# A change to a kernel

A Trainium2 kernel in Tile. Each change is traced through the code before it is run; then its result is given, and at the end why.

## The inputs

From the reference program:

~~~python
D_MODEL = 2048
BATCH = 1
SEQ = 256
DEPTH = 2
N_MIXERS = 2
N_MLA_LAYERS = (DEPTH + N_MIXERS - 1) // N_MIXERS
N_DIL_LAYERS = DEPTH // N_MIXERS
ROPE_THETA = 500000.0
NORM_EPS = 1e-6
ATTN_BLOCK = 128
MLA_HEADS = 16
MLA_Q_RANK = 512
MLA_KV_RANK = 512
MLA_NOPE = 128
MLA_ROPE = 64
MLA_V = 128
DIL_GROUPS = ((128, 1), (512, 4), (2048, 16))
DIL_HEADS = 16
DIL_HEAD_DIM = 128
DIL_ROT = DIL_HEAD_DIM // 4
FFN_HIDDEN = 5632
CONV_WIDTH = 3
kernel_name = "hybrid_mla_dilated_convffn"
_drawn_inputs = setup_inputs
def setup_inputs(seed: int = 0) -> dict:
    key = jax.random.key(seed)
    ks = iter(jax.random.split(key, 32))
    def w(shape, fan_in):
        return jax.random.normal(next(ks), shape, jnp.float32) * fan_in ** -0.5
    def gain(shape):
        return 1.0 + 0.01 * jax.random.normal(next(ks), shape, jnp.float32)
    NA, ND = N_MLA_LAYERS, N_DIL_LAYERS
    G = len(DIL_GROUPS)
    return {
        "x": jax.random.normal(next(ks), (BATCH, SEQ, D_MODEL), jnp.float32),
        "positions": jnp.broadcast_to(jnp.arange(SEQ, dtype=jnp.int32), (BATCH, SEQ)),
        "attn_norm": gain((DEPTH, D_MODEL)),
        "ffn_norm": gain((DEPTH, D_MODEL)),
        "final_norm": gain((D_MODEL,)),
        "mla_wq_a": w((NA, D_MODEL, MLA_Q_RANK), D_MODEL),
        "mla_q_norm": gain((NA, MLA_Q_RANK)),
        "mla_wq_b": w((NA, MLA_Q_RANK, MLA_HEADS * (MLA_NOPE + MLA_ROPE)), MLA_Q_RANK),
        "mla_wkv_a": w((NA, D_MODEL, MLA_KV_RANK + MLA_ROPE), D_MODEL),
        "mla_kv_norm": gain((NA, MLA_KV_RANK)),
        "mla_wkv_b": w((NA, MLA_KV_RANK, MLA_HEADS * (MLA_NOPE + MLA_V)), MLA_KV_RANK),
        "mla_wo": w((NA, MLA_HEADS * MLA_V, D_MODEL), MLA_HEADS * MLA_V),
        "dil_w_in": w((ND, D_MODEL, G * 3 * DIL_HEADS * DIL_HEAD_DIM), D_MODEL),
        "dil_wo": w((ND, DIL_HEADS * DIL_HEAD_DIM, D_MODEL), DIL_HEADS * DIL_HEAD_DIM),
        "ffn_w_up": w((DEPTH, D_MODEL, 2 * FFN_HIDDEN), D_MODEL),
        "ffn_conv_w": w((DEPTH, CONV_WIDTH, 2 * FFN_HIDDEN), CONV_WIDTH),
        "ffn_conv_b": 0.01 * jax.random.normal(next(ks), (DEPTH, 2 * FFN_HIDDEN), jnp.float32),
        "ffn_w_down": w((DEPTH, FFN_HIDDEN, D_MODEL), FFN_HIDDEN),
    }
def setup_inputs(seed=0):
    import zlib
    import numpy as np
    out = dict(_drawn_inputs(seed))
    spreads = {}
    factors = {'attn_norm': 8.0,
     'ffn_norm': 5.429,
     'final_norm': 5.878,
     'mla_q_norm': 8.0,
     'mla_kv_norm': 8.0,
     'ffn_conv_b': 5.536}
    for name, (base, spread) in spreads.items():
        noise = np.random.default_rng([zlib.crc32(name.encode()), seed]).standard_normal(out[name].shape)
        drawn = base * np.exp(spread * noise) if base else spread * noise
        out[name] = __import__('jax').numpy.asarray(drawn.astype(out[name].dtype))
    for name, factor in factors.items():
        out[name] = (out[name] * factor).astype(out[name].dtype)
    return out
~~~

## The kernel

This version passes the check below. Parts that the changes do not touch are left out, as marked.

~~~python
from contextlib import ExitStack
import numpy as np
import concourse.bass as bass
import concourse.tile as tile
from concourse import mybir
from concourse.bass import ts
F32 = mybir.dt.float32
F32R = mybir.dt.float32r
BF16 = mybir.dt.bfloat16
I32 = mybir.dt.int32
AF = mybir.ActivationFunctionType
ALU = mybir.AluOpType
PSUM = bass.MemoryType.PSUM
P = 128
T = 256
D = 2048
KC = D // P
EPS = 1e-6
THETA = 500000.0
RANK = 512
RC = RANK // P
HEADS = 16
WS = 1024
NG = 3
GROUPS = ((128, 1), (512, 4), (2048, 16))
FFN = 5632
FB = FFN // P
SEGS = ((0, 11), (11, 22), (22, 33), (33, 44))
HALF = 4 * P
AHEAD = 7
SEVEN = (15, 25, 35)
SINGLES = ((0, 1, 2, 3, 4, 5, 6, 11, 12, 13, 14), tuple(range(19, 25)), tuple(range(29, 35)), tuple(range(39, 44)))
FIRST = 12
PERIODS = ((0, 11, 12, 16, (20, 21, 22)), (11, 22, 23, 27, (31, 32, 33)), (22, 33, 34, 39, (38, 43)))
RATES = (0.85, 0.4, 0.6)
NEG = -1.0e30
G_ATTN, G_FFN, G_FIN, G_Q, G_KV, G_END = 0, 2 * KC, 4 * KC, 5 * KC, 5 * KC + RC, 5 * KC + 2 * RC
M_DIL = P + T
SWAP16 = [(i + 16) % 32 for i in range(32)]
def trunk_kernel(tc, x_d, pos_d, gain_d, conv_d, const_d, mask_d, wqa_d, wkva_d, wqb_d, wkvb_d, wo_d,
                 win_d, dwo_d, wup_d, wdn_d, out_d):
    nc = tc.nc
    with ExitStack() as ctx:
        const = ctx.enter_context(tc.tile_pool(name="const", bufs=1))
        resid = ctx.enter_context(tc.tile_pool(name="resid", bufs=1))
        wsp = ctx.enter_context(tc.tile_pool(name="wsp", bufs=5))
        act = ctx.enter_context(tc.tile_pool(name="act", bufs=16))
        tab = ctx.enter_context(tc.tile_pool(name="tab", bufs=1))
        work = ctx.enter_context(tc.tile_pool(name="work", bufs=4))
        small = ctx.enter_context(tc.tile_pool(name="small", bufs=4))
        hbm = ctx.enter_context(tc.tile_pool(name="hbm", bufs=1, space=bass.MemoryType.DRAM))
        pp = ctx.enter_context(tc.tile_pool(name="pp", bufs=4, space=PSUM))
        pss = ctx.enter_context(tc.tile_pool(name="pss", bufs=2, space=PSUM))
        pst = ctx.enter_context(tc.tile_pool(name="pst", bufs=1, space=PSUM))
        pso = ctx.enter_context(tc.tile_pool(name="pso", bufs=1, space=PSUM))
        ring = {}
        def load(src, n, tok=0):
            some_ahead()
            wide = ring["wide"]
            w = []
            for a in range(0, n, wide):
                m = min(n - a, wide)
                t = ring["pool"].tile([P, wide], F32, name="w", tag="w")
                nc.sync.dma_start(t[:, :m], src[:, a:a + m])
                w += [t[:, c:c + min(m - c, WS)] for c in range(0, m, WS)]
            parts = []
            for i, w in enumerate(w):
                m = w.shape[-1]
                wh = wsp.tile([P, WS], F32R, name="wh", tag="wh")
                wl = wsp.tile([P, WS], F32R, name="wl", tag="wl")
                if i * WS < tok:
                    state["split"] = nc.scalar.activation(wh[:, :m], w, AF.Copy)
                    nc.vector.tensor_sub(wl[:, :m], w, wh[:, :m].bitcast(F32))
                else:
                    for h, t in enumerate((wh, wl)):
                        src2 = w[:, h * WS // 2:(h + 1) * WS // 2].rearrange("p (k c) -> p k c", c=T)
                        t4 = t.rearrange("p (k s c) -> p k s c", s=2, c=T)
                        nc.scalar.activation(t4[:, :, 0, :], src2, AF.Copy)
                        nc.vector.tensor_sub(t4[:, :, 1, :], src2, t4[:, :, 0, :].bitcast(F32))
                parts.append((wh, wl))
            return parts
        def mm3(ps, ah, al, bh, bl, first, last):
            nc.tensor.matmul(ps, al, bh, start=first, stop=False)
            nc.tensor.matmul(ps, ah, bh, start=False, stop=False)
            nc.tensor.matmul(ps, ah, bl, start=False, stop=last)
        state = {"run": 0}
        def runs():
            state["run"] = 1 - state["run"]
            return (1 - state["run"], state["run"])
        def seeded(chunk, pool=pp, name="pp"):
            ps = pool.tile([P, 512], F32, name=name, tag=name)
            dst = ps.rearrange("p (s e a) -> p s e a", s=2, e=2)
            nc.scalar.activation(dst, chunk.unsqueeze(1).to_broadcast([P, 2, 2, P]), AF.Copy, scale=0.5)
            return ps
        def proj(w, xs, n, since=0, upto=None, ps=None, onto=False):
            if ps is None:
                ps = pp.tile([P, 512], F32, name="pp", tag="pp")
            ks = range(since, upto or n)
            order = runs()
            if since == 0:
                state["own", id(ps)] = None if onto else order[0]
            own = state["own", id(ps)]
            for i in order:
                for k in ks:
                    w_k = w[k * P // WS][i][:, k * P % WS:k * P % WS + P]
                    nc.tensor.matmul(ps[:, i * T:], w_k, xs[k][:, :(2 - i) * T], start=(k == 0 and i == own),
                                     stop=(k == n - 1), skip_group_check=(i != own))
            return ps
        def load_tok2(srcs, q):
            some_ahead()
            w = ring["pool"].tile([P, D], F32, name="w", tag="w")
# ... lines 112 to 115 left out
            for h in range(2):
                wh = wsp.tile([P, WS], F32R, name="wh", tag="wh")
                wl = wsp.tile([P, WS], F32R, name="wl", tag="wl")
# ... lines 119 to 124 left out
        def proj_tok2(w, pss_, xs, q):
            for k4, (wh, wl) in enumerate(w):
                k = 4 * q + k4
                for tt, ps in enumerate(pss_):
                    xh, xl = xs[k][:, ts(tt, P)], xs[k][:, T + tt * P:T + (tt + 1) * P]
                    nc.tensor.matmul(ps, xh, wh, start=k == 0, stop=False)
                    nc.tensor.matmul(ps, xl, wh, start=False, stop=False)
                    nc.tensor.matmul(ps, xh, wl, start=False, stop=k == KC - 1)
        def proj_short(w, xs, n, off):
            ps = pp.tile([P, 512], F32, name="pp", tag="pp")
            for k in range(n):
                a = off + k * P
                wh, wl = (t[:, a % WS:a % WS + P] for t in w[a // WS])
                mm3(ps[:, :T], wh, wl, xs[k][:, :T], xs[k][:, T:], k == 0, k == n - 1)
            return ps[:, :T]
        def proj_tok_short(pieces, xs, tt):
            ps = pp.tile([P, 512], F32, name="pp", tag="pp")
            n = 4 * len(pieces)
            for k in range(n):
                w = pieces[k // 4][k % 4 // 2][:, k % 2 * 2 * T:(k % 2 + 1) * 2 * T]
                mm3(ps[:, :T], xs[k][:, ts(tt, P)], xs[k][:, T + tt * P:T + (tt + 1) * P],
                    w[:, :T], w[:, T:], k == 0, k == n - 1)
            return ps[:, :T]
        pending = []
        steps = []
        ahead = []
        made = {}
        state["credit"] = state["rate"] = 0.0
        def half_of(layer, rows, j):
            if layer == 1:
                return rows if j is None else rows[:, j * WS:(j + 1) * WS]
            if j is None:
                return rows.rearrange("p (k c) -> p k c", c=P)
            return rows.rearrange("p (k j c) -> j p k c", j=2, c=P)[j]
        def plan_sums(layer, fours):
            copies, adds = [], []
            for fb0 in fours:
                t = {i: hbm.tile([4, P, WS], F32, name=f"t{i}_{layer}_{fb0}") for i in (1, 2, 3, 4)}
# ... lines 163 to 171 left out
                    last = (t[4][f], t[2][f])
                adds.append(last)
            late = 6
            for n in range(len(copies) + late):
                ahead.append((copies[n] if n < len(copies) else None, adds[n - late] if n >= late else None))
        def some_ahead():
            state["credit"] += state["rate"]
            while state["credit"] >= 1 and ahead:
                state["credit"] -= 1
                c, a = ahead.pop(0)
                made_by = []
                if c:
                    made_by.append(nc.gpsimd.dma_start(*c))
                if a:
                    made_by.append(nc.gpsimd.dma_start(*a, accum_op=ALU.add, max_dma_last_dim=WS))
                for i in made_by:
                    tc.add_manual_dep(i.ins, state["split"].ins.name, mybir.DependencyInfo(
                        mybir.DependencyClass.Sync, mybir.DependencyReason.SCHED_ONLY), reason="pace")
        def nothing():
            pass
        def together(*fs):
            return lambda: [f() for f in fs]
        def flush():
            while pending:
                e, ps = pending.pop(0)
                e(ps)
        def unit(project, evacuate):
            ps = project()
            if steps:
                steps.pop(0)()
            flush()
            pending.append((evacuate, ps))
        def joined(ps):
            t = work.tile([P, T], F32, name="lo", tag="lo", bufs=2)
            nc.scalar.activation(t, ps[:, T:], AF.Copy)
            u = work.tile([P, T], F32, name="sum", tag="tmp")
            nc.vector.tensor_add(u, ps[:, :T], t)
            return u
        ones = const.tile([P, 1], F32, name="ones")
        nc.vector.memset(ones, 1.0)
        gains = const.tile([P, G_END], F32, name="gains")
        xq = [resid.tile([P, 4 * T], F32, name=f"x{q}", tag=f"x{q}") for q in range(4)]
        xt = [xq[k // 4][:, ts(k % 4, T)] for k in range(KC)]
        def load_x(k, n, queue=nc.sync):
            queue.dma_start(xq[k // 4][:, k % 4 * T:(k % 4 + n) * T], x_d[:, k * T:(k + n) * T])
        zero = work.tile([P, T], F32, name="zero", tag="lo", bufs=2)
        nc.vector.memset(zero, 0.0)
        zero = zero.bitcast(BF16)
        idle = pss.tile([P, 512], F32, name="idle", tag="ps")
        def busy(n):
            for _ in range(n):
                nc.tensor.matmul(idle, zero[:, :P], zero, start=True, stop=True)
        busy(9)
        load_x(0, 1, nc.scalar)
        nc.scalar.dma_start(gains, gain_d)
        warm = const.tile([P, 1], F32, name="warm")
        nc.scalar.activation(warm, ones, AF.Copy)
        cst = const.tile([P, 4 + P], F32, name="cst")
        ident = cst[:, 4:4 + P]
        negh = const.tile([P, 2], F32, name="negh")
        nc.gpsimd.memset(negh, -0.5)
        xs = [None] * KC
        dil_rope = []
        def squares(src, i, name, adder=nc.vector):
            if i == 0:
                acc = small.tile([P, T], F32, name="acc", tag="acc", bufs=1)
                state[name] = acc
                nc.scalar.activation(acc, src, AF.Square)
            else:
                sq = small.tile([P, T], F32, name="sq", tag="sq", bufs=1)
                nc.scalar.activation(sq, src, AF.Square)
                adder.tensor_add(state[name], state[name], sq)
        def split(dst, src, gcol):
            nc.scalar.activation(dst[0], src, AF.Copy, scale=gcol)
            nc.vector.scalar_tensor_tensor(dst[1], src, gcol, dst[0].bitcast(F32),
                                           op0=ALU.mult, op1=ALU.subtract)
        def chunk_ready(k, goff, paired=False, sq=True):
            x = resid.tile([P, 2 * T], F32R, name=f"xs{k}", tag=f"xs{k}")
            dst, src = (x[:, :T], x[:, T:]), xt[k]
            if paired:
                dst = tuple(d.rearrange("p (e a) -> p e a", e=2) for d in dst)
                src = src.rearrange("p (a e) -> p e a", e=2)
            split(dst, src, gains[:, goff + k:goff + k + 1])
            if sq:
                squares(xt[k], k, "x")
            xs[k] = x
        def sumsq(name, paired=False, last=None):
            acc = state[name]
            acc = acc.rearrange("p (a e) -> p e a", e=2) if paired else acc.rearrange("p (e a) -> p e a", e=2)
            ps = pso.tile([P, 512], F32, name="po", tag="po")
            for tt in range(2):
                nc.tensor.matmul(ps[:, tt:tt + 1], acc[:, tt, :], ones, start=True, stop=last is None)
                if last is not None:
                    nc.tensor.matmul(ps[:, tt:tt + 1], last[:, ts(tt, P)], ones, start=False, stop=True)
            return ps[:, 0:2]
        def spread(col, name, pool):
            ps = pso.tile([P, 512], F32, name="po", tag="po")
            for tt in range(2):
                nc.tensor.matmul(ps[:, ts(tt, P)], col[:, tt:tt + 1].to_broadcast([P, P]), ident,
                                 start=True, stop=True)
            if pool is None:
                return ps[:, :T]
            t = pool.tile([P, T], F32, name=name, tag=name)
            nc.vector.tensor_copy(t, ps[:, :T])
            return t
        def rstd_x(paired=False, last=None):
            ps = sumsq("x", paired, last)
            ms = small.tile([P, 2], F32, name="ms", tag="ms")
            nc.vector.tensor_scalar(ms, ps, 1.0 / D, EPS, op0=ALU.mult, op1=ALU.add)
            r = small.tile([P, 2], F32, name="rcol", tag="rcol")
            nc.gpsimd.tensor_tensor(r, ms, negh, op=ALU.pow)
            return r
        def rstd_rank(name, rcol):
            ps = sumsq(name)
            r2 = small.tile([P, 2], F32, name="r2", tag="r2")
            nc.vector.tensor_mul(r2, rcol, rcol)
            ms = small.tile([P, 2], F32, name="ms", tag="ms")
            nc.vector.scalar_tensor_tensor(ms, ps, 1.0 / RANK, r2, op0=ALU.mult, op1=ALU.mult)
            nc.vector.tensor_scalar(ms, ms, EPS, None, op0=ALU.add)
            s = small.tile([P, 2], F32, name="s2", tag="s2")
            nc.gpsimd.tensor_tensor(s, ms, negh, op=ALU.pow)
            nc.vector.tensor_mul(s, s, rcol)
            return s
        def softmax(p, ps, mask, scale):
            mx = small.tile([P, 1], F32, name="mx", tag="mx")
            nc.vector.tensor_tensor_reduce(out=p, in0=ps, in1=mask, scale=scale, scalar=-3.0e38,
                                           op0=ALU.add, op1=ALU.max, accum_out=mx)
            nm = small.tile([P, 1], F32, name="nm", tag="nm")
            nc.vector.tensor_scalar(nm, mx, -1.0, None, op0=ALU.mult)
            sm = small.tile([P, 1], F32, name="sm", tag="sm")
            nc.scalar.activation(p, p, AF.Exp, bias=nm, accum_out=sm)
            rs = small.tile([P, 1], F32, name="rs", tag="rs")
            nc.vector.reciprocal(rs, sm)
            nc.vector.tensor_scalar(p, p, rs, None, op0=ALU.mult)
        def transpose_p(blocks, dst):
            for a in range(0, len(blocks), 4):
                part = blocks[a:a + 4]
                ps = pst.tile([P, 512], F32, name="pt", tag="pt")
                for i, b in enumerate(part):
                    nc.tensor.transpose(ps[:, ts(i, P)], b, ident)
                n = len(part) * P
                nc.scalar.activation(dst[:, a * P:a * P + n], ps[:, :n], AF.Copy)
        def split_to(dst, src):
            n = src.shape[-1]
            nc.scalar.activation(dst[:, :n], src, AF.Copy)
            nc.vector.tensor_sub(dst[:, n:], src, dst[:, :n].bitcast(F32))
        def split_act(ps):
            o = act.tile([P, 2 * T], F32R, name="a", tag="a")
            split_to(o, ps)
            return o
        def tokens(k, paired=False):
            return xt[k].rearrange("p (a e) -> p e a" if paired else "p (e a) -> p e a", e=2)
        def add_residual(k, ps):
            for a in (ps[:, :T], ps[:, T:]):
                nc.vector.tensor_add(xt[k], xt[k], a)
        def keep_residual(k, ps, paired=False):
            t = work.tile([P, T], F32, name="lo", tag="lo", bufs=2)
            nc.scalar.activation(t, ps[:, T:], AF.Copy)
            hi, lo = (a.rearrange("p (e a) -> p e a", e=2) for a in (ps[:, :T], t))
            nc.vector.tensor_add(tokens(k, paired), hi, lo)
        def out_proj(w_d, os, goff, onto=False, then=None):
            def bank(b):
                return seeded(tokens(b, True)) if onto else None
            def finish(b, ps):
                if onto:
                    keep_residual(b, ps, True)
                else:
                    add_residual(b, ps)
                chunk_ready(b, goff)
            flush()
            steps[:] = [s for s in steps if s is not nothing]
            early = []
            while steps:
                steps.pop(0)()
                if steps:
                    steps.pop(0)()
                b = len(early)
                w = load(w_d[b], D, tok=D)
                early.append((w, proj(w, os, KC, upto=HEADS - 2, ps=bank(b), onto=onto)))
            for b, (w, ps) in enumerate(early):
                proj(w, os, KC, since=HEADS - 2, ps=ps)
                finish(b, ps)
            if then:
                steps.append(then)
            for b in range(len(early), KC):
                w = load(w_d[b], D, tok=D)
                ps = bank(b)
                unit(lambda: proj(w, os, KC, ps=ps, onto=onto), lambda ps, b=b: finish(b, ps))
            flush()
        def rope_tables(fcol, rows, name, pos, pool):
            a = work.tile([P, T], F32, name="ang", tag="tmp")
            n = work.tile([P, T], F32, name="nrot", tag="tmp")
# ... lines 364 to 376 left out
            c = pool.tile([P, T], F32, name="c" + name, tag="c" + name)
            s = pool.tile([P, T], F32, name="s" + name, tag="s" + name)
# ... lines 379 to 384 left out
        def rope(dst, ps, ctab, stab, rows):
            sh = work.tile([P, T], F32, name="sh", tag="tmp")
            r = slice(0, rows)
            nc.vector.tensor_mul(dst, ps, ctab)
            nc.vector.stream_shuffle(sh[r], ps[r], SWAP16)
            nc.vector.tensor_mul(sh[r], sh[r], stab[r])
            nc.vector.tensor_add(dst[r], dst[r], sh[r])
        def mla():
            mask = lat.tile([P, P + T], F32, name="mask")
            def keep_rank(name, b, res, ps):
                t = work.tile([P, T], F32, name="lo", tag="lo", bufs=2)
                nc.scalar.activation(t, ps[:, T:], AF.Copy)
                a = lat.tile([P, T], F32, name=f"rank{b}", tag=f"rank{b}")
                nc.vector.tensor_add(a, ps[:, :T], t)
                squares(a, b, name)
                res.append(a)
            st = {}
            def x_col():
                st["r"] = rstd_x()
            def x_spread():
                st["rb"] = spread(st["r"], "rb", tab)
            def rank_col(name):
                st[name] = rstd_rank(name, st["r"])
            def normed(name, raw, goff):
                s_b = spread(st[name], name, None)
                st[name + "n"] = []
                for b, a in enumerate(raw):
                    nc.vector.tensor_mul(a, a, s_b)
                    h = lat.tile([P, 2 * T], F32R, name=f"{name}h{b}")
                    split((h[:, :T], h[:, T:]), a, gains[:, goff + b:goff + b + 1])
                    st[name + "n"].append(h)
            pos_f = lat.tile([P, T], F32, name="pos_f")
            heads_of = lat.tile([P, 2], F32, name="heads_of")
            for i in range(2):
                for e in range(2):
                    nc.gpsimd.memset(heads_of[64 * i:64 * i + 64, e:e + 1], float(i == e))
            def latent_tables():
                pos_i = work.tile([P, T], I32, name="pos_i", tag="tmp")
                nc.sync.dma_start(pos_i, pos_d.partition_broadcast(P))
                nc.vector.tensor_copy(pos_f, pos_i)
                st["m"] = rope_tables(0, P, "m", pos_f.rearrange("p (e a) -> p e a", e=2), lat)
            def dilated_tables():
                dil_rope.extend(rope_tables(1, 32, "d", pos_f.rearrange("p (a e) -> p e a", e=2), tab))
            qa, ckv = [], []
            banks = [pp.tile([P, 512], F32, name="pp", tag="pp") for _ in range(RC)]
            late = 5
            for k in range(KC):
                n = 1 if k < 4 else 2
                if k % 4 == 0:
                    w = ring["pool"].tile([P, D], F32, name="w", tag="w")
                if k % 2 == 0:
                    wh = wsp.tile([P, WS], F32R, name="wh", tag="wh")
                    wl = wsp.tile([P, WS], F32R, name="wl", tag="wl")
                c = k % 2 * RANK
                if k % n == 0:
                    a = k % 4 * RANK
                    nc.sync.dma_start(w[:, a:a + n * RANK], wqa_d[k // 4][:, a:a + n * RANK])
                    if k > 0:
                        load_x(k, n)
                if k == 0:
                    chunk_ready(k, G_ATTN, sq=False)
                m = min(n, 2) * RANK
                if k % min(n, 2) == 0:
                    a = k % 4 * RANK
                    nc.scalar.activation(wh[:, c:c + m], w[:, a:a + m], AF.Copy)
                    nc.vector.tensor_sub(wl[:, c:c + m], w[:, a:a + m], wh[:, c:c + m].bitcast(F32))
                if k > 0:
                    chunk_ready(k, G_ATTN, sq=False)
                order = runs()
                for i in order:
                    for b in range(RC):
                        cb = c + b * P
                        nc.tensor.matmul(banks[b][:, i * T:], (wh, wl)[i][:, cb:cb + P], xs[k][:, :(2 - i) * T],
                                         start=(k == 0 and i == 0), stop=(k == KC - 1), skip_group_check=(i == 1))
                if k >= late:
                    squares(xt[k - late], k - late, "x", nc.gpsimd)
            for k in range(KC - late, KC):
                squares(xt[k], k, "x", nc.gpsimd)
            for b in range(RC):
                keep_rank("sq", b, qa, banks[b])
            nc.sync.dma_start(cst, const_d)
            nc.sync.dma_start(mask, mask_d[:, :M_DIL])
            steps.extend([nothing, together(x_col, lambda: rank_col("sq")),
                          together(x_spread, lambda: normed("sq", qa, G_Q)), latent_tables])
            for b in range(RC):
                w = load(wkva_d[b], D, tok=D)
                ps = pss.tile([P, 512], F32, name="ps", tag="ps") if b == 0 else None
                unit(lambda: proj(w, xs, KC, ps=ps), lambda ps, b=b: keep_rank("skv", b, ckv, ps))
            kpe = lat.tile([P, T], F32, name="kpe")
            kpes = lat.tile([P, 2 * T], F32R, name="kpes")
            def keep_kpe(ps):
                ps = joined(ps)
                nc.vector.tensor_mul(ps, ps, st["rb"])
                rope(kpe, ps, *st["m"], P)
                split_to(kpes, kpe)
            w = load(wkva_d[RC], D, tok=D)
            flush()
            steps.append(lambda: rank_col("skv"))
            unit(lambda: proj(w, xs, KC), keep_kpe)
            state["rate"] = RATES[0]
            steps.append(lambda: normed("skv", ckv, G_KV))
            scale = float((128 + 64) ** -0.5)
            os = []
            spare = {"k1": [0, 1, 2, 3], "q1": [4, 5, 6, 7], "v0": [8, 9], "pt0": [10, 11], "qps": [12, 13, 14, 15]}
            def split_tile(what):
                i = spare[what].pop(0)
                spare[what].append(i)
                return resid.tile([P, 2 * T], F32R, name=what, tag=f"xs{i}")
            def project(j):
                wq = load(wqb_d[j], 3 * RC * P, tok=D)
                wkv = load(wkvb_d[j], 4 * RC * P, tok=WS)
                h = {}
                def keep_q(e, ps):
                    q0 = att.tile([P, P], F32, name="q0", tag="q0", bufs=4)
                    nc.scalar.activation(q0, ps[:, :P], AF.Copy)
                    q1 = split_tile("q1")[:, :T]
                    split_to(q1, ps[:, P:])
                    h["q", e] = (q0, q1)
                def keep_qpe(ps):
                    qp = att.tile([P, T], F32, name="qp", tag="qp")
                    rope(qp, ps, *st["m"], P)
                    for e in range(2):
                        qp0 = att.tile([P, P], F32, name="qp0", tag="qp0", bufs=4)
                        nc.scalar.activation(qp0, qp[:, :P], AF.Copy, scale=heads_of[:, e:e + 1])
                        qps = split_tile("qps")[:, :T]
                        split((qps[:, :P], qps[:, P:]), qp[:, P:], heads_of[:, e:e + 1])
                        h["pe", e] = (qp0, qps)
                def keep_k(e, ps):
                    k0 = att.tile([P, P], F32, name="k0", tag="k0", bufs=4)
                    nc.scalar.activation(k0, ps[:, :P], AF.Copy)
                    k1 = split_tile("k1")
                    split_to(k1, ps)
                    h["k", e] = (k0, k1)
                def keep_v0(ps):
                    v0 = split_tile("v0")
                    split_to(v0, ps)
                    h["v0"] = v0
                def keep_v1(ps):
                    v1 = att.tile([P, T], F32, name="v1", tag="v1")
                    nc.scalar.activation(v1, ps, AF.Copy)
                    h["v1"] = v1
                for e in range(2):
                    unit(lambda: proj_short(wq, st["sqn"], RC, e * RC * P), lambda ps, e=e: keep_q(e, ps))
                unit(lambda: proj_short(wq, st["sqn"], RC, 2 * RC * P), keep_qpe)
                for e in range(2):
                    unit(lambda: proj_short(wkv, st["skvn"], RC, e * RC * P), lambda ps, e=e: keep_k(e, ps))
                unit(lambda: proj_tok_short(wkv[1:], st["skvn"], 0), keep_v0)
                unit(lambda: proj_tok_short(wkv[1:], st["skvn"], 1), keep_v1)
                return h
            def attend(h, e):
                def scores():
                    (q0, q1), (k0, k1), (qp0, qps) = h["q", e], h["k", e], h["pe", e]
                    p = att.tile([P, 3 * P], F32, name="p", tag="p")
                    ps0, ps1 = (pss.tile([P, 512], F32, name="ps", tag="ps") for _ in range(2))
                    mm3(ps1[:, :T], q1[:, :P], q1[:, P:], k1[:, :T], k1[:, T:], True, False)
                    mm3(ps1[:, :T], qps[:, :P], qps[:, P:], kpes[:, :T], kpes[:, T:], False, True)
                    nc.tensor.matmul(ps0[:, :P], q0, k0, start=True, stop=False)
                    nc.tensor.matmul(ps0[:, :P], qp0, kpe[:, :P], start=False, stop=True)
                    softmax(p[:, P:], ps1[:, :T], mask[:, P:], scale)
                    softmax(p[:, :P], ps0[:, :P], mask[:, :P], scale)
                    h["p", e] = p
                def turn():
                    p = h["p", e]
                    pt = pst.tile([P, 512], F32, name="pt", tag="pt")
                    for i in range(3):
                        nc.tensor.transpose(pt[:, ts(i, P)], p[:, ts(i, P)], ident)
                    pt0 = split_tile("pt0")
                    split_to(pt0, pt[:, :T])
                    pt1 = att.tile([P, P], F32, name="pt1", tag="pt1")
                    nc.scalar.activation(pt1, pt[:, T:T + P], AF.Copy)
                    h["pt", e] = (pt0, pt1)
                def values():
                    v0, v1, (pt0, pt1) = h["v0"], h["v1"], h["pt", e]
                    if e == 0:
                        po = pso.tile([P, 512], F32, name="po", tag="po")
                    else:
                        po = pst.tile([P, 512], F32, name="pt", tag="pt")
                    mm3(po[:, :T], v0[:, ts(e, P)], v0[:, T + e * P:T + (e + 1) * P], pt0[:, :T], pt0[:, T:],
                        True, False)
                    nc.tensor.matmul(po[:, P:T], v1[:, ts(e, P)], pt1, start=False, stop=True)
                    os.append(split_act(po[:, :T]))
                return scores, turn, values
            v = nothing
            for j in range(HEADS // 2):
                h = project(j)
                (s0, t0, v0), (s1, t1, v1) = attend(h, 0), attend(h, 1)
                if j < HEADS // 2 - 1:
                    steps.extend([s0, v, nothing, together(s1, t0), nothing, nothing, together(v0, t1)])
                    v = v1
                else:
                    steps.extend([together(v, s0), s1, t0, t1, v0, v1])
            out_proj(wo_d, os, G_FFN, then=dilated_tables)
        def dilated():
            masks = lat.tile([P, 2, 2 * T], F32, name="masks")
# ... lines 579 to 583 left out
            def col():
                tabs["r"] = rstd_x(paired=True)
            def tables():
                rb = spread(tabs["r"], "rb", tab)
                tabs["s"] = lat.tile([P, T], F32, name="sdr")
                nc.vector.tensor_mul(tabs["s"][0:32], s_d[0:32], rb[0:32])
                tabs["c"] = lat.tile([P, T], F32, name="cdr")
                nc.vector.tensor_copy(tabs["c"], rb)
                nc.vector.tensor_mul(tabs["c"][0:32], c_d[0:32], rb[0:32])
            steps.extend([col, tables])
            def project(j):
                h = {}
                def keep_qk(what, ps):
                    if what[1] == 0:
                        t = work.tile([P, T], F32, name="qk0", tag="tmp")
                    else:
                        t = att.tile([P, T], F32, name="qk", tag="qk", bufs=8)
                    rope(t, joined(ps), tabs["c"], tabs["s"], 32)
                    if what[1] == 0:
                        h[what] = att.tile([P, 2 * T], F32R, name="qks", tag="qks", bufs=4)
                        split_to(h[what], t)
                    else:
                        h[what] = t
# ... lines 607 to 609 left out
                def keep_v(g, pss_):
                    for tt, ps in enumerate(pss_):
                        col = tabs["r"][:, tt:tt + 1]
                        if g == 0:
                            v = att.tile([P, 4 * T], F32R, name="vs", tag="vs", bufs=2)
                            split((v[:, :2 * T], v[:, 2 * T:]), ps, col)
                        else:
                            v = att.tile([P, 2 * T], F32, name="v", tag="v", bufs=4)
                            nc.scalar.activation(v, ps, AF.Copy, scale=col)
                        values[g, tt] = v
                for g in range(NG):
                    base = (j * NG + g) * 6
                    for i, what in enumerate("qk"):
                        for e in range(2):
                            w = load(win_d[base + 2 * i + e], D, tok=D)
                            unit(lambda: proj(w, xs, KC), lambda ps, what=what, g=g, e=e: keep_qk((what, g, e), ps))
                    if j % 2 == 0:
                        srcs = [(win_d[b + 4], win_d[b + 5]) for b in (base, base + 6 * NG)]
                        pss_ = [pp.tile([P, 512], F32, name="pp", tag="pp") for _ in range(2)]
                        for q in range(4):
                            w = load_tok2(srcs, q)
                            def quarter():
                                proj_tok2(w, pss_, xs, q)
                                return pss_
                            unit(quarter, (lambda p, g=g: keep_v(g, p)) if q == 3 else (lambda p: None))
                return h
            def attend(h, e, c):
                def scores():
                    ss = [pss.tile([P, 512], F32, name="ps", tag="ps") for _ in range(2)]
                    q, k = h["q", 0, e], h["k", 0, e]
                    for t, s in enumerate(ss):
                        mm3(s[:, :T], q[:, ts(t, P)], q[:, ts(2 + t, P)], k[:, :T], k[:, T:], True, True)
                    for t, s in enumerate(ss):
                        for g in (1, 2):
                            nc.tensor.matmul(s[:, ts(g + 1, P)], h["q", g, e][:, ts(t, P)],
                                             h["k", g, e][:, ts(t, P)], start=True, stop=True)
                        p = att.tile([P, 2 * T], F32, name="p", tag="p", bufs=3)
                        softmax(p, s, masks[:, t, :], scale)
                        h["p", e, t] = p
                def turn(half):
                    if half == 0:
                        ps = pst.tile([P, 512], F32, name="pt", tag="pt")
                    elif e == 0:
                        ps = pso.tile([P, 512], F32, name="po", tag="po")
                    else:
                        ps = pss.tile([P, 512], F32, name="ps", tag="ps")
# ... lines 656 to 658 left out
                    if half == 0:
                        h["pt", e, 0] = att.tile([P, 8 * P], F32R, name="pts", tag="pts", bufs=1)
                        split_to(h["pt", e, 0], ps)
                    else:
                        h["pt", e, 1] = att.tile([P, 4 * P], F32, name="pT", tag="pT", bufs=1)
                        nc.scalar.activation(h["pt", e, 1], ps, AF.Copy)
                def values():
                    pts, pt = h["pt", e, 0], h["pt", e, 1]
                    po = pso.tile([P, 512], F32, name="po", tag="po")
                    def near(kb, first, last):
                        v = h["v"][0, kb]
                        mm3(po[:, :T], v[:, c:c + P], v[:, 2 * T + c:2 * T + c + P], pts[:, ts(kb, T)],
                            pts[:, ts(2 + kb, T)], first, last)
# ... lines 672 to 679 left out
            for j in range(HEADS // 2):
                h = project(j)
                (s0, ta0, tb0, v0), (s1, ta1, tb1, v1) = (attend(h, e, (j % 2 * 2 + e) * P) for e in range(2))
                steps.extend([s0, nothing, together(s1, ta0, tb0), nothing, together(v0, ta1, tb1), v1])
            state["rate"] = 0.0
            out_proj(dwo_d, os, G_FFN + KC, onto=True)
        def ffn(layer, goff, ready):
            gl = {}
            rb = {}
            convs = fpool.tile([P, FB * 2 * 4], F32, name="convs")
            nc.sync.dma_start(convs, conv_d[layer])
            upad = []
            for i in range(4):
                u = fpool.tile([P, T + 2], F32, name=f"upad{i}")
                nc.gpsimd.memset(u[:, 0:2], 0.0)
                upad.append(u)
            def col():
                rb["r"] = rstd_x()
                rb["n"] = small.tile([P, 2], F32, name="ms", tag="ms")
                nc.vector.tensor_scalar(rb["n"], rb["r"], -1.0, None, op0=ALU.mult)
            def wide():
                rb["b"] = spread(rb["r"], "rb", tab)
            def halves(kk):
                return (kk, kk + KC // 2) if layer == 1 else (2 * kk, 2 * kk + 1)
            forms = []
            def make_forms(kk):
                y = []
                for k in halves(kk):
                    t = work.tile([P, T], F32, name="y", tag="tmp")
                    nc.scalar.activation(t, xt[k], AF.Copy, scale=gains[:, goff + k:goff + k + 1])
                    y.append(t)
                a = act.tile([P, 2 * T], F32, name="a", tag="a")
                s1, s2, s3, s4 = (a[:, ts(i, P)] for i in range(4))
                nc.vector.tensor_sub(s1, y[1][:, P:], y[0][:, P:])
                nc.vector.tensor_add(s2, s1, y[0][:, :P])
                nc.vector.tensor_sub(s3, y[0][:, :P], y[0][:, P:])
                nc.vector.tensor_sub(s4, y[1][:, :P], s2)
                f = fpool.tile([P, 2 * HALF], F32R, name=f"forms{kk}")
                split_to(f, a)
                forms.append(f)
            steps.extend([col, wide])
            for kk in range(KC // 2):
                steps.extend([lambda kk=kk: make_forms(kk)] + [nothing] * (kk % 2 if layer else 0))
            def stationary(name, kk):
                if name[0] == "s":
                    a = (int(name[1]) - 1) * P
                    return forms[kk][:, a:a + P], forms[kk][:, HALF + a:HALF + a + P]
                x, a = xs[halves(kk)[int(name[2]) - 1]], (int(name[1]) - 1) * P
                return x[:, a:a + P], x[:, T + a:T + a + P]
            products = {1: ("a11", (0, 0)), 2: ("a12", (0, 1)), 3: ("s4", (1, 1)), 4: ("a22", 4), 5: ("s1", 1),
                        6: ("s2", 2), 7: ("s3", 3)}
            def seven_ahead(fb0):
                t = made[layer, fb0]
# ... lines 733 to 735 left out
                def product(i, q):
                    name, what = products[i]
                    if q == 0:
                        ps[i] = pss.tile([P, 512], F32, name="ps", tag="ps")
# ... lines 740 to 743 left out
                    for b in range(4 // n):
                        w = ring["pool"].tile([P, wide], F32, name="w", tag="w")
# ... lines 746 to 763 left out
                    for h, w5 in enumerate(tiles):
                        wh = wsp.tile([P, WS], F32R, name="wh", tag="wh")
                        wl = wsp.tile([P, WS], F32R, name="wl", tag="wl")
# ... lines 767 to 779 left out
                def settle():
                    while sums:
                        sums.pop(0)()
                def scaled(o, r, j):
                    nc.scalar.activation(o, o, AF.Copy, scale=rb[r][:, j:j + 1])
                def use(i):
                    p = ps[i]
                    if i == 1:
                        a = fpool.tile([P, 2 * HALF], F32, name="t13", tag="t13")
                        b = fpool.tile([P, 2 * HALF], F32, name="t24", tag="t24")
# ... lines 790 to 813 left out
                def turn(f):
                    pool, name = ((pst, "pt"), (pso, "po"))[f % 2]
                    pt = pool.tile([P, 512], F32, name=name, tag=name)
                    for h in range(2):
                        for tt in range(2):
                            nc.tensor.transpose(pt[:, ts(2 * h + tt, P)], u[tt + 1, h + 1][:, ts(f, P)], ident)
                    for h in range(2):
                        conv(fb0 + f, h, pt[:, ts(h, T)], False)
# ... lines 822 to 826 left out
            def seven_here(fb0):
                ps = {}
                products = {1: ("a11", 0, 0), 2: ("a12", 0, 1), 5: ("s1", 1, 0), 7: ("s3", 1, 1), 6: ("s2", 2, 0),
                            4: ("a22", 2, 1)}
                def product(i, name, kk, wh, wl):
                    xh, xl = stationary(name, kk)
                    nc.tensor.matmul(ps[i], xh, wh, start=(kk == 0), stop=False)
                    nc.tensor.matmul(ps[i], xl, wh, start=False, stop=False)
                    nc.tensor.matmul(ps[i], xh, wl, start=False, stop=(kk == KC // 2 - 1))
                def pair():
                    wh = wsp.tile([P, WS], F32R, name="wh", tag="wh")
                    wl = wsp.tile([P, WS], F32R, name="wl", tag="wl")
                    return wh, wl
                raw = {}
                def first(kk):
                    if kk == 0:
                        for i, (pool, name) in zip(products, ((pss, "ps"), (pss, "ps"), (pst, "pt"), (pso, "po"), (pp, "pp"),
                                                              (pp, "pp"))):
                            ps[i] = pool.tile([P, 512], F32, name=name, tag=name)
                    w = ring["pool"].tile([P, D], F32, name="w", tag="w")
# ... lines 847 to 852 left out
                    t13 = fpool.tile([P, 2 * HALF], F32, name="t13", tag="t13")
                    t24 = fpool.tile([P, 2 * HALF], F32, name="t24", tag="t24")
# ... lines 855 to 862 left out
                def second(kk):
                    w5, t1, t4, t24 = raw[0]
                    dh, dl = pair()
                    nc.vector.tensor_add(t4[:, 0], w5[:, 1, 1], t1[:, 0])
                    nc.vector.tensor_add(t4[:, 1], t4[:, 0], w5[:, 0, 1])
                    nc.scalar.activation(dh, t24, AF.Copy)
                    nc.vector.tensor_sub(dl, t24, dh.bitcast(F32))
                    some([None, None, (dh, dl)], kk, (6, 4))
                def some(pieces, kk, numbers):
                    for i in numbers:
                        name, piece, h = products[i]
                        product(i, name, kk, *(t[:, ts(h, HALF)] for t in pieces[piece]))
                u = {}
                def sums():
                    a = fpool.tile([P, 2 * HALF], F32, name="t13", tag="t13")
                    b = fpool.tile([P, 2 * HALF], F32, name="t24", tag="t24")
# ... lines 879 to 888 left out
                def third(q):
                    if q == 0:
                        ps[3] = pss.tile([P, 512], F32, name="ps", tag="ps")
                    w = ring["pool"].tile([P, D], F32, name="w", tag="w")
# ... lines 893 to 904 left out
                def last_sum():
                    nc.vector.tensor_sub(u[1, 2], ps[3], u[1, 2])
                    nc.scalar.activation(u[1, 2], u[1, 2], AF.Copy, scale=rb["r"][:, 0:1])
                def turn(f):
                    pool, name = ((pst, "pt"), (pso, "po"))[f % 2]
                    pt = pool.tile([P, 512], F32, name=name, tag=name)
                    for h in range(2):
                        for t in range(2):
                            nc.tensor.transpose(pt[:, ts(2 * h + t, P)], u[t + 1, h + 1][:, ts(f, P)], ident)
                    for h in range(2):
                        conv(fb0 + f, h, pt[:, ts(h, T)], False)
                return ([lambda kk=kk, f=f: f(kk) for kk in range(KC // 2) for f in (first, second)], sums, [lambda q=q: third(q) for q in range(2)],
                        last_sum, [lambda f=f: turn(f) for f in range(4)])
            def conv(fb, i, u, padded):
                cw = (fb * 2 + i) * 4
                c = fpool.tile([P, T], F32, name="cv", tag="cv", bufs=4)
# ... lines 921 to 931 left out
            def keep(fb, i, ps):
                u = upad[(fb * 2 + i) % 4]
                nc.vector.tensor_mul(u[:, 2:], joined(ps), rb["b"])
                conv(fb, i, u, True)
            slots = []
            def slot():
                if slots:
                    for move in slots.pop(0):
                        move()
                        state["run"] = 0
            def up(fb):
                for i in range(2):
                    w = load(wup_d[layer, fb * 2 + i], D, tok=D)
                    unit(lambda: proj(w, xs, KC), lambda ps, i=i: keep(fb, i, ps))
                    slot()
            def down(a, b, lastly=False):
                def finish(c, ps):
                    keep_residual(c, ps)
                    if lastly:
                        ready(c)
                gs, n = [gl[f] for f in range(a, b)], b - a
                c = 0
                if lastly:
                    early = []
                    late = (1, 2)[layer]
                    for c in range(2 + layer):
                        w = load(wdn_d[layer, c, :, a * P:b * P], n * P, tok=D)
                        ps = seeded(tokens(c), *((pss, "ps") if layer == 1 and c < 2 else (pp, "pp")))
                        early.append((w, proj(w, gs, n, upto=n - late, ps=ps, onto=True)))
                    for c, (w, ps) in enumerate(early):
                        finish(c, proj(w, gs, n, since=n - late, ps=ps))
                    c = len(early)
                ps = seeded(tokens(c))
                for c in range(c, KC):
                    w = load(wdn_d[layer, c, :, a * P:b * P], n * P, tok=D)
                    unit(lambda: proj(w, gs, n, ps=ps, onto=True), lambda ps, c=c: finish(c, ps))
                    if c < KC - 1:
                        ps = seeded(tokens(c + 1))
                    slot()
            def put(rows, at, *moves):
                rows[at].extend(moves)
            def deal(moves, rows, counts):
                for row, n in zip(rows, counts):
                    row.extend(moves[:n])
                    del moves[:n]
            if layer == 0:
                slots = [[] for _ in range(2 * len(SINGLES[0]))]
                m, settle, turns = seven_ahead(AHEAD)
                for at in (2, 3, 4, 5, 6, 7, 9, 10, 11, 11, 12, 13, 13, 14):
                    put(slots, at, m.pop(0))
                put(slots, 15, settle)
                deal(turns, slots[16:], (1, 1, 1, 1))
                for n, singles in enumerate(SINGLES):
# ... lines 985 to 988 left out
                    if n < len(SEVEN):
# ... lines 990 to 992 left out
                        sums()
                        steps.extend([nothing, *thirds, last_sum, nothing, nothing, together(*turns[:2]), nothing,
                                      together(*turns[2:])])
                flush()
                state["rate"] = RATES[1]
# ... lines 998 to 1003 left out
            for s, (a, b, one, two, singles) in enumerate(PERIODS):
# ... lines 1005 to 1008 left out
                else:
                    put(ups[s - 1], 0, m.pop(0))
                    put(ups[s - 1], 1, m.pop(0))
                    deal(m, ups[s - 1][4:], (2, 2))
                    deal(m, downs[s], (2, 2, 2, 2))
                if two:
                    m, settle2, turns2 = seven_ahead(two)
                    put(downs[s], 4, settle, m.pop(0))
                    put(downs[s], 5, m.pop(0))
                    deal(turns, downs[s][6:], (2, 0, 2))
                    deal(m, downs[s][8:], (1, 1, 2, 2, 2, 2, 2))
# ... lines 1020 to 1038 left out
        def final(c):
            if c < KC - 1:
                squares(xt[c], c, "x")
            else:
                state["last"] = small.tile([P, T], F32, name="last", tag="sq", bufs=1)
                nc.scalar.activation(state["last"], xt[c], AF.Square)
            nc.scalar.activation(xt[c], xt[c], AF.Copy, scale=gains[:, G_FIN + c:G_FIN + c + 1])
        with tc.tile_pool(name="wst0", bufs=3) as wst:
            ring.update(pool=wst, wide=D)
            with tc.tile_pool(name="lat0", bufs=1) as lat, tc.tile_pool(name="att0", bufs=2) as att:
                mla()
            with tc.tile_pool(name="ffn0", bufs=1) as fpool:
                ffn(0, G_FFN, lambda c: chunk_ready(c, G_ATTN + KC, paired=True))
            state["rate"] = RATES[2]
            with tc.tile_pool(name="lat1", bufs=1) as lat, tc.tile_pool(name="att1", bufs=2) as att:
                dilated()
        with tc.tile_pool(name="wst1", bufs=6) as wst, tc.tile_pool(name="ffn1", bufs=1) as fpool:
            ring.update(pool=wst, wide=WS)
            ffn(1, G_FFN + KC, final)
        zero = work.tile([P, T], F32, name="zero", tag="lo", bufs=2)
        nc.vector.memset(zero, 0.0)
        zero = zero.bitcast(BF16)
        idle = pss.tile([P, 512], F32, name="idle", tag="ps")
# ... lines 1062 to 1071 left out
def _blocks(w):
    K, N = w.shape
    return w.reshape(K // P, P, N // P, P).transpose(2, 1, 0, 3).reshape(N // P, P, K)
def _layout(i):
# ... lines 1076 to 1083 left out
    wqa = i["mla_wq_a"][0].reshape(4, 4, P, RANK).transpose(0, 2, 1, 3).reshape(4, P, D)
    wkva = i["mla_wkv_a"][0]
    pe = wkva[:, RANK:][:, perm]
    wkva = _blocks(np.concatenate([wkva[:, :RANK], pe, pe], axis=1))
    wqb = i["mla_wq_b"][0].reshape(RANK, HEADS, 192)
    nope = wqb[:, :, :P].reshape(RC, P, HEADS // 2, 2, P)
# ... lines 1090 to 1117 left out
    return dict(x=x, pos=i["positions"][0], gain=gain, conv=conv, const=const, mask=mask,
                wqa=wqa, wkva=wkva, wqb=wqb, wkvb=wkvb, wo=_blocks(i["mla_wo"][0]),
                win=win, dwo=_blocks(i["dil_wo"][0]), wup=wup, wdn=wdn)
def kernel(**inputs):
# ... lines 1122 to 1125 left out
    for name, a in _layout({k: np.asarray(v) for k, v in inputs.items()}).items():
        a = np.ascontiguousarray(a)
        arrays[f"in_{name}"] = a
        args.append(nc.dram_tensor(f"in_{name}", a.shape, mybir.dt.from_np(a.dtype), kind="ExternalInput").ap())
    args.append(nc.dram_tensor("out_y", (P, KC * T), F32, kind="ExternalOutput").ap())
# ... lines 1131 to 1136 left out
~~~

## The check

Each version is built for the chip and then run in the instruction-level simulator with its race detector on. The run must end, and the outputs must be finite and agree with the reference within bounds. A version can fail by a data race, a semaphore race, a deadlock, NaN or inf, wrong values, a read of memory that it has not written, or a refusal by the build. The simulator fills memory that was never written with NaN and refuses most reads of bytes that still belong to an earlier tile. Tile gives a tile its slot at its first write; tiles of one tag take their slots in the order in which the code first writes them, while other ready work may be reordered; a deadlock over slots is found when the kernel is built. The race detector takes semaphore waits and drains, with what follows from them, as order. Queue order serves between TensorE's matmuls and transposes, except in the row-tile case below; on another engine it does not order a compute instruction's write after an earlier compute instruction's read, whatever the distance. It also counts as data races, when nothing orders them, two engines on one PSUM bank and 32-partition quadrant, reads included; two matmuls from different row tiles of one tiling mode into one bank and quadrant; and two Pool instructions in which different Q7 cores both read or both write the same 16 partitions, the cores being counted from each operand's start partition. A wait on an engine's compute instruction covers its earlier compute instructions. Most reads of SBUF or PSUM bytes last written under another tensor's name are refused, padding included.

## Change 1, to the kernel above

~~~diff
--- before.py
+++ after.py
@@ -234,7 +234,7 @@
         dil_rope = []
         def squares(src, i, name, adder=nc.vector):
             if i == 0:
-                acc = small.tile([P, T], F32, name="acc", tag="acc", bufs=1)
+                acc = small.tile([P, T], F32, name="acc", tag="acc", bufs=2)
                 state[name] = acc
                 nc.scalar.activation(acc, src, AF.Square)
             else:
@@ -283,12 +283,12 @@
             return r
         def rstd_rank(name, rcol):
             ps = sumsq(name)
-            r2 = small.tile([P, 2], F32, name="r2", tag="r2")
+            r2 = small.tile([P, 2], F32, name="r2", tag="r2", bufs=1)
             nc.vector.tensor_mul(r2, rcol, rcol)
             ms = small.tile([P, 2], F32, name="ms", tag="ms")
             nc.vector.scalar_tensor_tensor(ms, ps, 1.0 / RANK, r2, op0=ALU.mult, op1=ALU.mult)
             nc.vector.tensor_scalar(ms, ms, EPS, None, op0=ALU.add)
-            s = small.tile([P, 2], F32, name="s2", tag="s2")
+            s = small.tile([P, 2], F32, name="s2", tag="s2", bufs=2)
             nc.gpsimd.tensor_tensor(s, ms, negh, op=ALU.pow)
             nc.vector.tensor_mul(s, s, rcol)
             return s
@@ -458,16 +458,17 @@
                                          start=(k == 0 and i == 0), stop=(k == KC - 1), skip_group_check=(i == 1))
                 if k >= late:
                     squares(xt[k - late], k - late, "x", nc.gpsimd)
-            for k in range(KC - late, KC):
-                squares(xt[k], k, "x", nc.gpsimd)
+            wkva = [load(wkva_d[0], D, tok=D)]
             for b in range(RC):
                 keep_rank("sq", b, qa, banks[b])
+            for k in range(KC - late, KC):
+                squares(xt[k], k, "x")
             nc.sync.dma_start(cst, const_d)
             nc.sync.dma_start(mask, mask_d[:, :M_DIL])
-            steps.extend([nothing, together(x_col, lambda: rank_col("sq")),
-                          together(x_spread, lambda: normed("sq", qa, G_Q)), latent_tables])
+            steps.extend([nothing, x_col, together(x_spread, lambda: rank_col("sq")),
+                          together(lambda: normed("sq", qa, G_Q), latent_tables)])
             for b in range(RC):
-                w = load(wkva_d[b], D, tok=D)
+                w = wkva.pop() if wkva else load(wkva_d[b], D, tok=D)
                 ps = pss.tile([P, 512], F32, name="ps", tag="ps") if b == 0 else None
                 unit(lambda: proj(w, xs, KC, ps=ps), lambda ps, b=b: keep_rank("skv", b, ckv, ps))
             kpe = lat.tile([P, T], F32, name="kpe")
~~~

### Trace

1. Hunks in order.
 - `squares`: tag "acc" in pool `small` goes from `bufs=1` to `bufs=2`; each tile is [128, 256] fp32, 1024 B per partition.
 - `rstd_rank`: tag "r2" goes from 4 to 1 slot and tag "s2" from 4 to 2; both are [128, 2] fp32.
 - `mla`: `load(wkva_d[0], D, tok=D)` moves ahead of the four `keep_rank("sq", ...)` calls. It touches ring tag "w" and tags "wh"/"wl". The last five x squares move behind those calls and add on VectorE instead of GpSimd.
 - `steps`: `rank_col("sq")` moves from the x_col step to the x_spread step, and `normed("sq")` moves into the latent_tables step.
 - Loop: b=0 takes `wkva.pop()`; b=1..3 load as before.

2. "acc" slots. Does every accumulator find its slot? First writes in code order are x at k=5 (`squares(xt[0], 0, "x", nc.gpsimd)`), then sq in `keep_rank("sq", 0)`, then skv in `keep_rank("skv", 0)`. x takes slot 0 and sq takes slot 1. skv waits for x's release, whose last reader is the `sumsq("x")` matmuls in `x_col`. With one slot, sq itself had to wait for that read, which forced x_col ahead of it. Now the x tail comes after sq's first write in code, so a single slot would still need only x-side work; two slots remove the wait altogether. Later accumulators (ffn, dilated) each follow the reader of the one two places back.

3. Tag "sq", `bufs=1`. Its first writes now run x1..x10, then sq1..sq3, then x11..x15, then skv1..3. Could x11 wait on something that needs x11? x11's slot needs sq3's add into the sq accumulator. That needs bank 3, a "lo" tile and rank3, none of which depends on the x tail. The sq accumulator is in slot 1 without waiting for x. The chain moves. This step would have been a cycle with one "acc" slot: sq's accumulator would wait for x's sum, which needs x11, which waits for sq3. `bufs=2` is what breaks it.

4. The x accumulation now crosses engines: ten adds by GpSimd (k=1..10), then `adder=nc.vector` for k=11..15. All name the same tile `state["x"]`, so Tile emits the wait between the Pool write of k=10 and the VectorE read-write of k=11. Operands are full 128-partition SBUF tiles starting at partition 0, legal on VectorE, and their quadrants agree. Sixteen squares in all: k=0..10 in the loop (loop k=5..15), k=11..15 after it. The count is complete.

5. The moved load. Ring "w" has 3 slots; wqa takes four tiles, so wkva block 0 is the fifth and waits for the second wqa tile, read by splits already traced. "wh"/"wl" have 5 slots: the wqa loop makes 8 pairs, the load pairs 9 and 10, which wait for the matmuls of pairs 4 and 5. None waits on `keep_rank`. `some_ahead` runs with rate 0.0 and `ahead` empty, so `state["split"]` is not needed. `runs()` is not called in `load`, so parity is unchanged. b=1..3 load d[1..3]; block 0 is used once.

6. Steps by unit. b=0 pops `nothing`. b=1 pops `x_col`, then flushes skv0. b=2 pops `x_spread` and `rank_col("sq")`, then flushes skv1. b=3 pops `normed("sq")` and `latent_tables`, then flushes skv2. `flush()` does skv3, and the kpe unit pops `rank_col("skv")`. `st["r"]` precedes `rank_col`, `st["sq"]` precedes `normed`, and `st["rb"]`, `st["m"]` precede `keep_kpe`. Each dictionary key is set first.

7. Tags "rank0".."rank3" have one slot shared by qa and ckv. skv0 and skv1 are now traced before `normed("sq")` reads qa[0] and qa[1]. Does that lock? The first write of skv's rank0 waits for qa[0]'s release. Meanwhile skv0 and skv1 hold both "lo" slots, one "ps" bank and one "pp" bank. What does `normed("sq")` need? `x_col` (x accumulator, a "po" bank), `x_spread` (po, rb), `sumsq("sq")` (po), r2, ms, s2, another po, and fresh `sqh` tiles. No "lo" tile and no held bank is among them. Its `tensor_mul(a, a, s_b)` and `split` can go ahead as other ready work, then rank0 frees. `latent_tables` uses tag "tmp" in its printed part; the body of `rope_tables` is left out. skv2's "lo" comes afterwards. skv0 was already ahead of `normed` before the change, so only rank1 is new to this pattern. The proj matmuls of b=2 and b=3 use two of the remaining three pp banks, so PE is not stopped either.

8. "po" has one bank: x_col, rb spread, sq sumsq, sq spread, each read by VectorE before the next is first written; all are traced in this order. `s_b` is the only PSUM input of its multiply, legal.

9. r2 is made twice (sq, skv); skv's waits for sq's read in `scalar_tensor_tensor`. s2 is made twice with two slots. sq's is read in `normed`'s spread. No hold-up.

10. Space, per partition, with tiles padded to 32 B. const 32+352+32+544+32 = 992. resid 16384+32768 = 49152. wsp 40960. act 32768. tab 3072. work 6144. small before: acc 1024, sq 1024, eight tags of four 32 B slots 1024, so 3072; after: 3072+1024-96-64 = 3936. wst 24576 in either phase. Common sum after: 161600.
 - mla: lat 28192, att 14336, total 204128.
 - dilated: masks 4096, sdr and cdr 2048, att 8192+8192+8192+8192+6144+4096+2048 = 45056; total 212800.
 - ffn: 1408+4224+32768+8192+4096 = 50688; total 212288.
 The Trainium skill gives about 208 KiB usable. The printed tiles fit, with next to nothing to spare in dilated and about 500 B in ffn. Parts of dilated, conv and the seven_* functions are left out, so a further small tile there cannot be excluded. The cuts to r2 and s2 save 160 B, which looks like fitting to this very limit. The printed lines do not exceed it.

11. Values: only the order of fp32 additions is unaffected or trivially changed; `rank_col("sq")` uses the same r and sum. `cst` (ident) and `mask` DMAs still precede their readers in `spread` and `softmax`.

12. Weighing. The riskiest new arrangement is the x tail behind the sq squares through the single "sq" slot, closed by `tag="acc", bufs=2`; next is rank1 waiting on a later-traced `normed`, closed by `normed` needing nothing that skv0 or skv1 holds. The remaining doubt is the SBUF total, with next to nothing to spare on printed lines. A pass is forecast, with a build refusal for space the main alternative.

Verdict before the run: it passes the check (chance of passing: 83 in 100).

### Result

The version passed the check.

## Why change 1 passed

A near version deadlocked:

~~~text
DeadlockException: Deadlock detected!
Tile acc_445 (needed by I-446, InstActivation from kernel.py::239) is waiting for a slot of tag 'acc' (without tag= or offset=, a tile's tag is its name) of pool 'small' (bufs=1); all of that tag's slots are held by acc_257.
Tile sq_458 (needed by I-459, InstActivation from kernel.py::242) is waiting for a slot of tag 'sq' (without tag= or offset=, a tile's tag is its name) of pool 'small' (bufs=1); all of that tag's slots are held by sq_451.
[cut]
~~~

From that version to this one:

~~~diff
--- before.py
+++ after.py
@@ -235,5 +235,5 @@
         def squares(src, i, name, adder=nc.vector):
             if i == 0:
-                acc = small.tile([P, T], F32, name="acc", tag="acc", bufs=1)
+                acc = small.tile([P, T], F32, name="acc", tag="acc", bufs=2)
                 state[name] = acc
                 nc.scalar.activation(acc, src, AF.Square)
@@ -284,10 +284,10 @@
         def rstd_rank(name, rcol):
             ps = sumsq(name)
-            r2 = small.tile([P, 2], F32, name="r2", tag="r2")
+            r2 = small.tile([P, 2], F32, name="r2", tag="r2", bufs=1)
             nc.vector.tensor_mul(r2, rcol, rcol)
             ms = small.tile([P, 2], F32, name="ms", tag="ms")
             nc.vector.scalar_tensor_tensor(ms, ps, 1.0 / RANK, r2, op0=ALU.mult, op1=ALU.mult)
             nc.vector.tensor_scalar(ms, ms, EPS, None, op0=ALU.add)
-            s = small.tile([P, 2], F32, name="s2", tag="s2")
+            s = small.tile([P, 2], F32, name="s2", tag="s2", bufs=2)
             nc.gpsimd.tensor_tensor(s, ms, negh, op=ALU.pow)
             nc.vector.tensor_mul(s, s, rcol)
~~~

The riskiest place is the single "sq" slot after the move. By the settled rule, tiles of one tag are first written in code order: x1 to x10, then sq1 to sq3 from `keep_rank("sq", b, qa, banks[b])`, then x11 to x15. The x accumulator is freed only after `sumsq("x")` in `x_col`, which needs x11 to x15.

`acc = small.tile([P, T], F32, name="acc", tag="acc", bufs=2)` gives the sq accumulator its own slot. sq1 to sq3 can then be added and release "sq" to the x tail.

The near version had `bufs=1` there. Its message says acc_445 waits for the slot held by acc_257, and sq_458 for the slot held by sq_451. By code order, acc_257 is likely the x accumulator, acc_445 the sq accumulator, and sq_451 and sq_458 the squares of ranks 1 and 2. The addition that frees sq_451 goes into acc_445, acc_445 waits for x's end, and x11 stands behind the rank squares in "sq".

The kernel before the change also had one "acc" slot. It traced the x tail before `keep_rank("sq", ...)`, so x could finish without sq.

Rank tiles shared with skv stay safe: `normed("sq")` needs nothing that skv0 or skv1 holds.

On a chip. No chip run of this version is shown, and a pass in the simulator leaves that open.

The trace in hindsight. The forecast was right. Step 3 decided it: "`bufs=2` is what breaks it", and the near version's message bears that out.

Step 2 is false in "a single slot would still need only x-side work": x11 to x15 queue behind sq1 to sq3 in the one "sq" slot, and those need the sq accumulator. Step 3 corrected it. Step 5's "`ahead` empty" is not shown, since the calls of `plan_sums` are left out; the rate of 0.0 alone keeps `some_ahead` idle there.

The sums of step 10 recount: 161600 common, 204128, 212800 and 212288, leaving next to nothing in dilated and about 500 B in ffn of about 212,800. They rest on left-out parts of dilated, conv and the seven_* functions, and step 7 on the left-out body of `rope_tables`. The build's success settles the space doubt and the rank1 wait.

To carry over. When writes of one accumulation are moved behind those of another that shares a one-slot scratch tag, check that the second accumulator can get its slot before the first has finished.
